# A change to a kernel

A Trainium2 kernel in raw Bass. Each change is traced through the code before it is run; then its result is given, and at the end why.

## The inputs

From the reference program:

~~~python
D_MODEL = 1024
BATCH = 1
SEQ = 1024
DEPTH = 2
N_A = DEPTH // 2
N_B = DEPTH - N_A
RET_HEADS = 4
RET_QK_DIM = D_MODEL // RET_HEADS
RET_V_DIM = 2 * D_MODEL // RET_HEADS
RET_CHUNK = 128
ROPE_BASE = 10000.0
RET_IN_WIDTH = 2 * RET_HEADS * RET_QK_DIM + 2 * RET_HEADS * RET_V_DIM
FOX_HEADS = 16
FOX_HEAD_DIM = D_MODEL // FOX_HEADS
Q_BLOCK = 128
FORGET_BIAS_CENTER = 2.0
D_FF = 4 * D_MODEL
EPS = 1e-6
MAX_POS_OFFSET = 4096
kernel_name = "yoco_retention_forgetting_attention_adaln"
_drawn_inputs = setup_inputs
def setup_inputs(seed: int = 0) -> dict:
    key = jax.random.key(seed)
    ks = jax.random.split(key, 24)
    f32 = jnp.float32
    D = D_MODEL
    def w(k, shape, fan_in, s=1.0):
        return jax.random.normal(k, shape, f32) * (s * fan_in ** -0.5)
    def gain(k, shape):
        return 1.0 + 0.02 * jax.random.normal(k, shape, f32)
    x = jax.random.normal(ks[0], (BATCH, SEQ, D), f32)
    c = jax.random.normal(ks[1], (BATCH, D), f32)
    offset = jax.random.randint(ks[2], (BATCH, 1), 0, MAX_POS_OFFSET, dtype=jnp.int32)
    positions = offset + jnp.arange(SEQ, dtype=jnp.int32)[None, :]
    return {
        "x": x,
        "c": c,
        "positions": positions,
        "norm_mix_gain": gain(ks[3], (DEPTH, D)),
        "norm_mlp_gain": gain(ks[4], (DEPTH, D)),
        "w_ada": w(ks[5], (DEPTH, D, 6 * D), D, 0.5),
        "b_ada": 0.02 * jax.random.normal(ks[6], (DEPTH, 6 * D), f32),
        "w_mlp_in": w(ks[7], (DEPTH, D, D_FF), D),
        "w_mlp_out": w(ks[8], (DEPTH, D_FF, D), D_FF),
        "ret_w_in": w(ks[9], (N_A, D, RET_IN_WIDTH), D),
        "ret_norm_gain": gain(ks[10], (N_A, RET_HEADS, RET_V_DIM)),
        "ret_w_out": w(ks[11], (N_A, RET_HEADS * RET_V_DIM, D), RET_HEADS * RET_V_DIM),
        "kv_norm_gain": gain(ks[12], (D,)),
        "kv_w_ada": w(ks[13], (D, 2 * D), D, 0.5),
        "kv_b_ada": 0.02 * jax.random.normal(ks[14], (2 * D,), f32),
        "kv_w": w(ks[15], (D, 2 * D + FOX_HEADS), D),
        "forget_bias": FORGET_BIAS_CENTER + 0.1 * jax.random.normal(ks[16], (FOX_HEADS,), f32),
        "k_norm_gain": gain(ks[17], (FOX_HEAD_DIM,)),
        "fox_w_in": w(ks[18], (N_B, D, 2 * D), D),
        "q_norm_gain": gain(ks[19], (N_B, FOX_HEAD_DIM)),
        "fox_w_out": w(ks[20], (N_B, D, D), D),
    }
def setup_inputs(seed=0):
    import zlib
    import numpy as np
    out = dict(_drawn_inputs(seed))
    spreads = {}
    factors = {'norm_mix_gain': 7.494,
     'norm_mlp_gain': 4.746,
     'ret_norm_gain': 8.0,
     'kv_norm_gain': 31.413,
     'kv_b_ada': 8.0,
     'forget_bias': 8.0,
     'k_norm_gain': 32.922,
     'q_norm_gain': 32.906}
    for name, (base, spread) in spreads.items():
        noise = np.random.default_rng([zlib.crc32(name.encode()), seed]).standard_normal(out[name].shape)
        drawn = base * np.exp(spread * noise) if base else spread * noise
        out[name] = __import__('jax').numpy.asarray(drawn.astype(out[name].dtype))
    for name, factor in factors.items():
        out[name] = (out[name] * factor).astype(out[name].dtype)
    return out
~~~

## The kernel

This version passes the check below. Parts that the changes do not touch are left out, as marked.

~~~python
from contextlib import ExitStack
import numpy as np
import concourse.bass as bass
from concourse import mybir
ALU = mybir.AluOpType
ACT = mybir.ActivationFunctionType
AX = mybir.AxisListType
F32 = mybir.dt.float32
F32R = mybir.dt.float32r
BF16 = mybir.dt.bfloat16
I32 = mybir.dt.int32
P = 128
D = 1024
S = 1024
KT = D // P
HALF = 512
RET_HEADS = 4
RET_DK = D // RET_HEADS
# ... lines 19 to 41 left out
class Tally:
    def __init__(self, sem):
        self.sem, self.n, self.run = sem, 0, 0
    def add(self, ins):
# ... lines 46 to 57 left out
def build(nc, x, vec_a, vec_b, forget_bias, positions, w_ada, kv_w_ada, w_mlp_in, w_mlp_out, ret_w_in,
          ret_w_out, kv_w, fox_w_in, fox_w_out, ret_decay, out):
    with ExitStack() as ctx:
        def sem(name):
            return ctx.enter_context(nc.semaphore(name))
        def sb(name, shape, dt=F32):
            return ctx.enter_context(nc.sbuf_tensor(name, shape, dt))
        def region(nbytes, *layouts):
            base, sets = nc.sbuf_base, []
            for layout in layouts:
                with ExitStack() as scope:
                    sets.append([scope.enter_context(nc.sbuf_tensor(n, s, d)) for n, s, d in layout])
                    assert nc.sbuf_base - base <= nbytes + 64, (layout[0][0], nc.sbuf_base - base)
            sb(f"region_of_{layouts[0][0][0]}", [P, nbytes // 4])
# ... lines 72 to 78 stand in the diff
             ("rg", [P, VT, S], F32), ("rdec", [P, 388], F32), ("qdec", [P, 260], F32),
             ("rs", [P, 2, 384], F32), ("k_tok", [P, 2, HALF], F32), ("qd", [P, 2, 768], F32)],
            [("q1", [P, 3, S], F32R), ("k1", [P, 3, S], F32R), ("q2", [P, 3, S], F32R), ("k2", [P, 3, S], F32R),
# ... lines 82 to 91 stand in the diff
            [("z_hi", [P, 4, S], F32R), ("z_lo", [P, 4, S], F32R)],
            [("stage", [P, 6, S], F32), ("cosT", [P, S], F32), ("sinT", [P, S], F32)],
            [("under_stage", [P, 6, S], F32), ("wf", [P, KT, P], F32R)],
# ... lines 95 to 97 left out
            [("above_sq", [P, 4, S], F32), ("sq_low", [P, 2, S], F32R)])
        w_raw = sb("w_raw", [P, 2, 2048])
        w_hi = sb("w_hi", [P, 2, 2048], F32R)
# ... lines 101 to 107 stand in the diff
        one_col = sb("one_col", [P, 1])
        ident_b = sb("ident_b", [P, P], BF16)
        mask_b = sb("mask_b", [P, P], BF16)
        ada = sb("ada", [P, 112])
# ... lines 112 to 118 left out
        x_sums = sb("x_sums", [P, 8])
        f_bias = sb("f_bias", [FOX_HEADS, 1])
        chunk_decay = sb("chunk_decay", [P, 1])
        rstd = low_tiles[:, 0, :]
# ... lines 123 to 130 stand in the diff
        y_ret = misc[:, 0:2, :].rearrange("p a (b n) -> p (a b) n", n=HALF)
        y_sq = misc[:, 2, :].rearrange("p (b n) -> p b n", n=HALF)
        z_ret = misc[:, 3, :].rearrange("p (b n) -> p b n", n=HALF)
        rstd_ret = misc[:, 4, 0:HALF]
# ... lines 135 to 153 left out
        def half(hf):
            return slice(hf * HALF, (hf + 1) * HALF)
# ... lines 156 to 165 left out
        def scratch(name, shape):
            return nc.dram_tensor(name, shape, F32, kind="Internal").ap()
        qk_s = scratch("qk_s", (16, P, S))
        g_s = scratch("g_s", (16, P, S))
        v_s = scratch("v_s", (S, 2 * D))
        fk_hi_s, fk_lo_s = scratch("fk_hi_s", (8, P, S)), scratch("fk_lo_s", (8, P, S))
# ... lines 172 to 178 stand in the diff
        stage_dma = [sem(f"stage_dma{i}") for i in range(8)]
        w_loaded = [sem(f"w_loaded{i}") for i in range(2)]
        ada_first_loaded = [sem(f"ada_first_loaded{i}") for i in range(8)]
# ... lines 182 to 184 left out
        w_begun = sem("w_begun")
        a_full, a_free = sem("a_full"), sem("a_free")
# ... lines 187 to 199 left out
        z_ready, z_hi_done, z_lo_done = sem("z_ready"), sem("z_hi_done"), sem("z_lo_done")
# ... lines 201 to 219 left out
        s_full, s_read, max_split_done, max_loaded = (
            sem("s_full"), sem("s_read"), sem("max_split_done"), sem("max_loaded"))
        st_full, exp_done, pv_done = sem("st_full"), sem("exp_done"), sem("pv_done")
# ... lines 223 to 232 stand in the diff
        z_last_loaded = sem("z_last_loaded")
        C = 2 * P
        KT_BANK = (7, 4, 5)
        fox_blocks = [(hf, b, max(P * b, HALF * hf), HALF * (hf + 1) - max(P * b, HALF * hf))
# ... lines 237 to 268 left out
        xin = [stage[:, t, :] for t in range(6)] + [w_raw[:, 1, 0:S], low_tiles[:, 0, :]]
        squared = misc[:, 0:2, :]
        T_SLOT = 4
        ADA_PIECES = ((0, 2), (2, 4), (4, 5), (5, 6), (6, 7), (7, 8))
# ... lines 273 to 295 stand in the diff
            for e in pieces_of[n][:-1]:
                n_mid += 1
                mid_of[e] = n_mid
            for m in range(4):
                for at in ADDS[i]:
                    before = tile_adds.get((at, m), 0)
# ... lines 302 to 305 left out
        def ring_a(t, slot):
            if slot == RING_X:
                return xa_hi[:] if t is w_hi else xa_lo[:]
            return t[:, slot // 2, slot % 2 * S:slot % 2 * S + S]
        def ring_b(t, slot):
# ... lines 311 to 326 stand in the diff
                eng.wait_ge(o_full, layer * 4 * NP + 4 * n + 4)
            else:
                eng.wait_ge(piece_used, layer * N_MID + mid_of[e])
        block = ctx.enter_context(nc.Block())
        @block.sync
        def _(sp):
# ... lines 333 to 335 left out
            def load_pair(p, slot, src, first=False):
                if not first:
                    sp.wait_ge(lo_done, p - 1)
                dst = w_raw[:, slot, :].rearrange("p (k m) -> p k m", k=src.shape[1])
                sp.dma_start(dst, src).then_inc(w_loaded[slot], 16)
# ... lines 341 to 382 left out
            def mlp_loads(base, layer):
                with sp.Fori(0, 8) as s:
# ... lines 385 to 444 stand in the diff
            with sp.Fori(0, 2) as i:
                for j in range(2):
                    load_pair(i * 2 + (W_FK + j), j, in_pair(kv_w, i * 512 + 256 * j))
            with sp.Fori(0, 2) as i:
# ... lines 449 to 453 left out
            def save_max(h):
                sp.wait_ge(s_read, h * 9 + 9)
                for n in range(2):
                    row = fox_tiles(h)[2][68 + n:69 + n, :].bitcast(F32)
                    sp.dma_start(row, max_rows[8 * n:8 * n + 8, :]).then_inc(max_loaded, 16)
            for g in range(2):
                for j in range(2):
                    load_pair(g * 2 + (W_FOX + j), j, out_pair(fox_w_out, g * 512, j))
                for h in range(9) if g == 0 else range(9, FOX_HEADS):
                    if h == 0:
                        sp.wait_ge(h_part_free, 1)
                        for dst, src in head_parts(1)[:4]:
                            sp.dma_start(dst, src).then_inc(second_qk_loaded, 16)
                    save_max(h)
            mlp_loads(W_MLP1, 1)
            for t in range(8):
                if t in (5, 7):
                    sp.wait_ge(out_copied, t // 2 - 1)
                else:
                    sp.wait_ge(a_free, A_OUT + (t if t < 5 else 5) + 1)
# ... lines 474 to 476 left out
        def _(pool):
            pool.dma_start(misc[:, 3, :].bitcast(I32), positions.partition_broadcast(P)).then_inc(pos_loaded, 16)
# ... lines 479 to 506 left out
            def sum_squares(a):
                for hf in range(2):
                    squares_before, sums_before = 16 * a - 8 + 8 * hf, 13 * (a - 1) + 7 * hf
                    for k in range(1, 8 - hf):
# ... lines 511 to 513 left out
                        before = squared[:, 0, half(hf)] if k == 1 else rstd[:, half(hf)]
# ... lines 515 to 534 left out
            for dst, src in ((rk_first[:], qk_s[8:10, :, 0:HALF].rearrange("a p n -> p a n")),
                             (rq_first[:], qk_s[0:2, :, 0:HALF].rearrange("a p n -> p a n")),
                             (rv_first[:], v_s[0:HALF, 0:RET_DV].rearrange("(b p) n -> p b n", p=P))):
                pool.dma_start(dst, src).then_inc(ret_first_loaded, 16)
# ... lines 539 to 558 left out
            for dst, src in ((rq[:, :, upper], qk_s[0:2, :, upper].rearrange("a p n -> p a n")),
                             (rk[:, :, upper], qk_s[8:10, :, upper].rearrange("a p n -> p a n")),
                             (rv[:, 4:8, :], v_s[upper, 0:RET_DV].rearrange("(b p) n -> p b n", p=P))):
                pool.dma_start(dst, src).then_inc(ret_second_loaded, 16)
# ... lines 563 to 565 left out
            with pool.Fori(1, RET_HEADS) as h:
                wait_run(d_full, h * 16 - 15)
                load_head(h)
                wait_run(y_used, h * 8)
# ... lines 570 to 617 stand in the diff
            def spill_heads(hi_s, lo_s, u_base):
                with pool.Fori(0, 2) as i:
# ... lines 620 to 629 left out
            for dst, at, row in ((gate_k_s, 0, f_hi_row), (gate_k_s, 1, f_lo_row), (gate_k_s, 2, plus_row),
# ... lines 631 to 633 left out
                pool.dma_start(dst[:, at, :], row).then_inc(f_saved, 16)
            spill_heads(fq_hi_s, fq_lo_s, 8)
            def load_qk(h, done, first=0):
                for dst, src in head_parts(h)[first:]:
                    pool.dma_start(dst, src).then_inc(done, 16)
            def load_v(h):
                at = h % 2 * 64
                rows = fv_s.rearrange("(b p) n -> p b n", p=P)[:, :, h * 64:h * 64 + 64]
                dst, done = (fv_first, first_v_loaded) if h == 0 else (fv[:, h % 2], fox_v_loaded[h % 2])
                pool.dma_start(dst[:, :, at:at + 64], rows).then_inc(done, 16)
# ... lines 644 to 682 left out
        def _(act):
            def log_and_exp():
                nc.scalar.preload_act_table_set("natural_log_exp_and_others")
            def prep(p, slot, first=False):
                act.wait_ge(w_loaded[slot], (p // 2) * 16 + 16 if isinstance(p, int) else p * 8 + (16 - 8 * slot))
                if not first:
                    act.wait_ge(w_begun, p)
                nc.scalar.activation(w_hi[:, slot, :], w_raw[:, slot, :], ACT.Copy).then_inc(hi_done, 1)
            def square(a, hf, k, d_end):
                act.wait_ge(d_free, d_end - 16 + 8 * hf + k + 2)
                if k >= 2:
                    act.wait_ge(sq_used, 13 * (a - 1) + 7 * hf + max(k - 2, 1))
                nc.scalar.activation(squared[:, k % 2, half(hf)], xT[:, k, half(hf)], ACT.Square)\
                  .then_inc(sq_ready, 1)
# ... lines 697 to 783 left out
            def ret_head(h, first=False):
                decay = rdec_first if first else rdec
                def keys(c):
                    act.wait_ge(kt_full, h * 3 + c + 1)
                    for b in range(2):
                        part, at = slice(b * C, b * C + C), 384 - P * b
# ... lines 790 to 794 left out
                def square(hf, v):
                    if v >= 2:
                        act.wait_ge(ysq_added, h * 6 + (3 * hf + 1))
                    if hf == 0:
                        act.wait_ge(y_copied, h * 8 + (v + 1))
                    nc.scalar.activation(y_sq[:, v % 2, :], y_ret[:, v, :] if hf == 0 else bank[v], ACT.Square)\
                      .then_inc(y_squared, 1)
                def root(hf):
                    sums = bank[7 if hf else 4]
# ... lines 804 to 808 left out
                def z_high(hf):
                    for v in range(VT):
                        act.wait_ge(z_ready, h * 8 + (4 * hf + v + 1))
                        nc.scalar.activation(z_hi[:, v, hf * HALF:(hf + 1) * HALF], z_ret[:, v % 2, :], ACT.Copy)\
                          .then_inc(z_hi_done, 1)
                keys(0)
                prep(h * 2 + (W_RET + 1), 1)
                for d in range(2):
                    act.wait_ge(kv_full, h * 6 + d + 1)
                    nc.scalar.activation(ret_state[:, d, :], bank[6 + d], ACT.Copy).then_inc(first_state_done, 1)
# ... lines 819 to 843 left out
            def mlp(layer, w_base, a_base, ready_base, z_base):
                def slice_(s, fin=False):
                    for j in range(4):
                        if j == 0:
                            prep(s * 2 + (w_base + 1), 1)
                        if j == 2 and not fin:
                            prep(s * 2 + (w_base + 2), 0)
                        act.wait_ge(a_full, s * 4 + (a_base + j + 1))
# ... lines 852 to 898 stand in the diff
            def head_norm_phase(trips, w_base, a_base, slot_base, u_base, between=None):
                def evac_head(i, j):
                    evac(i * 4 + a_base, j, (a_base + j) % 2, i * 16 + slot_base)
                def head_squares(i, j):
                    act.wait_ge(a_free, i * 4 + (a_base + j + 1))
# ... lines 904 to 912 left out
                def head_high(i, j):
# ... lines 914 to 916 left out
                    nc.scalar.activation(qk_hi[:, j % 2, :], stage[:, j, :], ACT.Copy).then_inc(qk_hi_done, 1)
# ... lines 918 to 977 left out
            def inverse_sum(h, n):
                sums = slice(64 - 64 * (h % 2), 128 - 64 * (h % 2))
# ... lines 980 to 986 left out
            def z_high(pr, n):
                cols = slice(HALF * n, HALF * (n + 1))
                act.wait_ge(y_gated, pr * 4 + n + 3)
                nc.scalar.activation(z_hi[:, pr % 4, cols], y_fox[:, cols], ACT.Copy).then_inc(z_hi_done, 1)
# ... lines 991 to 1013 left out
        def _(dve):
            step = Tally(dve_step)
            TT, TS, STT = nc.vector.tensor_tensor, nc.vector.tensor_scalar, nc.vector.scalar_tensor_tensor
# ... lines 1017 to 1019 left out
            def prep(p, slot):
                dve.wait_ge(hi_done, p + 1)
                TT(w_lo[:, slot, :], w_raw[:, slot, :], w_hi[:, slot, :].bitcast(F32), ALU.subtract)\
                    .then_inc(lo_done, 1)
# ... lines 1024 to 1200 left out
            def ret_head(h, add, first=False):
# ... lines 1202 to 1236 left out
                def z_low(hf, v):
                    cols = slice(hf * HALF, (hf + 1) * HALF)
                    n = h * 8 + (4 * hf + v + 1)
                    dve.wait_ge(z_hi_done, n)
                    TT(z_lo[:, v, cols], z_ret[:, v % 2, :], z_hi[:, v, cols].bitcast(F32), ALU.subtract)\
                        .then_inc(z_lo_done, 1)
                def add_squares(hf, v):
# ... lines 1244 to 1246 left out
                    before = y_sq[:, 0, :] if v == 1 else y_acc
# ... lines 1248 to 1280 left out
            def whole_head(h, first=False):
                def add(q):
# ... lines 1283 to 1291 left out
                whole_head(h)
            step.end(RET_HEADS - 2)
# ... lines 1294 to 1325 stand in the diff
                        dve.wait_ge(o_full, layer * 4 * NP + 4 * n + m + 1)
                        for (mh, th), before, _ in adds_of[n, m]:
                            if before:
                                dve.wait_ge(o_read, layer * N_ADD + before)
                            f = 4 * mh + m
                            x_half = xT[:, f, half(th)]
                            STT(out=x_half, in0=bank[at + m], scalar=ada[:, gate + f:gate + f + 1],
                                in1=x_half, op0=ALU.mult, op1=ALU.add).then_inc(o_read, 1)
# ... lines 1334 to 1353 stand in the diff
            next_input(2, 2, 0, D_FOX, ADA0 + 40, RING_MLP, W_FK, ADAKV + 8, KV_G)
            def head_norms(trips, w_base, a_base, u_base, gain_at, tiles_free, between=None):
                def apply(u, j):
                    dve.wait_ge(hrstd_done, u + (j + 1))
                    STT(out=stage[:, j, :], in0=stage[:, j, :], scalar=vec[:, gain_at:gain_at + 1],
                        in1=stage[:, T_SLOT + j % 2, :], op0=ALU.mult, op1=ALU.mult).then_inc(hn_done, 1)
                def low(u, j):
                    dve.wait_ge(qk_hi_done, u + (j + 1))
                    TT(stage[:, j, :], stage[:, j, :], qk_hi[:, j % 2, :].bitcast(F32), ALU.subtract)\
                        .then_inc(qk_lo_done, 1)
                def split_squares(u, j):
# ... lines 1365 to 1367 left out
                    TT(sq_low[:, j % 2, :], stage[:, T_SLOT + j % 2, :], sq_high[:, j % 2, :].bitcast(F32),
                       ALU.subtract).then_inc(hsq_low_done, 1)
# ... lines 1370 to 1435 left out
            def y_gate(h, n):
                cols = slice(HALF * n, HALF * (n + 1))
                mine, sums = (slice(64 * p, 64 * p + 64) for p in (h % 2, 1 - h % 2))
# ... lines 1439 to 1447 left out
            def z_low(pr, n):
                cols = slice(HALF * n, HALF * (n + 1))
                dve.wait_ge(z_hi_done, Z_FOX + pr * 2 + n + 1)
                TT(z_lo[:, pr % 4, cols], y_fox[:, cols], z_hi[:, pr % 4, cols].bitcast(F32), ALU.subtract)\
                    .then_inc(z_lo_done, 1)
# ... lines 1453 to 1512 left out
        def _(pe):
# ... lines 1514 to 1528 left out
            def in_unit(p, slot, u, a_job, a_par):
                if u == 0:
                    pe.wait_ge(lo_done, p + 1)
                pe.wait_ge(a_free, a_job - 1)
                outs = (bank[2 * a_par], bank[2 * a_par + 1])
                for k in range(KT):
                    split_product(outs, in_part(w_hi, slot, u, k), in_part(w_lo, slot, u, k), h_hi, h_lo, k,
                                  KT - 1, w_begun if (u == 0 and k == 0) else None, a_full)
# ... lines 1537 to 1694 left out
            def ret_head(h, after=None, first=False):
                def of(c):
                    return (rq_first, rk_first, rv_first) if first and c < 2 else (rq, rk, rv)
                def turn(c):
# ... lines 1699 to 1705 left out
                    for b in range(2):
                        for d in range(2):
                            tokens, at = slice((2 * c + b) * P, (2 * c + b + 1) * P), b * C + d * P
# ... lines 1709 to 1712 left out
                def score(c):
# ... lines 1714 to 1721 left out
                    q, k, _ = of(c)
# ... lines 1723 to 1740 left out
                def inside(c):
# ... lines 1742 to 1744 left out
                    v, at = of(c)[2], C * (c % 2)
# ... lines 1746 to 1752 left out
                def across(c):
# ... lines 1754 to 1758 left out
                    at = C * (c % 2)
# ... lines 1760 to 1784 left out
                def z_ready(hf, k):
# ... lines 1786 to 1792 left out
                out_halves(h * 2 + W_RET, h * 16 + D_RET, RING_RET, 1, z_ready, then, begun=True)
            ret_head(0, first=True)
            with pe.Fori(1, RET_HEADS - 1) as h:
# ... lines 1796 to 1803 stand in the diff
                    i, at = P_OF[n][1], (n + 1) % 2 * 4
                    for e in pieces_of[n]:
                        slot = ring_of[e][0]
                        pe.wait_ge(ring_a_lo, layer * NE + e + 1)
                        pe.wait_ge(ring_b_lo, layer * NE + e + 1)
                        for k in range(2):
# ... lines 1810 to 1812 left out
                            for m in range(4):
# ... lines 1814 to 1823 left out
                                if last:
                                    mm.then_inc(o_full, 1)
# ... lines 1826 to 1832 stand in the diff
                for n in range(NP):
                    if n == 1:
                        pe.wait_ge(a_free, a_base + 32)
# ... lines 1836 to 1840 left out
                pe.wait_ge(o_read, layer * N_ADD + adds_of[NP - 2, 3][-1][2])
                out_halves(w_base + 16, d_base, RING_MLP, 0, lambda hf, k: pe.wait_ge(z_lo_done, z_base + k + 1), then)
# ... lines 1843 to 1860 left out
            pe.wait_ge(a_free, A_FF - 1)
# ... lines 1862 to 1872 left out
            def score_tile(h, t):
# ... lines 1874 to 1887 left out
                dst, mine, w = score_pair(h, t), slice(i * P, (i + 1) * P), P * (i + 1)
# ... lines 1889 to 1900 left out
            def logits(h, n):
# ... lines 1902 to 1908 left out
                dst, keys, cols = bank[4 + e % 2][:, 0:w], slice(b * P, (b + 1) * P), slice(q0, q0 + w)
# ... lines 1910 to 2002 left out
    half = RET_DK // 2
# ... lines 2004 to 2030 left out
~~~

## The check

Each version is built for the chip and then run in the instruction-level simulator with its race detector on. The run must end, and the outputs must be finite and agree with the reference within bounds. A version can fail by a data race, a semaphore race, a deadlock, NaN or inf, wrong values, a read of memory that it has not written, or a refusal by the build. The simulator fills memory that was never written with NaN and refuses most reads of bytes that still belong to an earlier tile.

## Change 1, to the kernel above

~~~diff
--- before.py
+++ after.py
@@ -72,7 +72,7 @@
             return sets
         xT = sb("xT", [P, KT, S])
         ((h_hi, h_lo), (rq, rk, rv, rg, rdec, qdec, rs, k_tok, qd), (q1, k1, q2, k2, fv, fog, row_mask), (out_stage,),
-         (ada_first,), (z_raw, a_raw), (_, xb_hi, _, xb_lo, _, xa_lo, _, xa_hi)) = region(
+         (ada_first,), (a_bufs,), (_, xa_hi, _, xa_lo)) = region(
             64 * 1024,
             [("h_hi", [P, KT, S], F32R), ("h_lo", [P, KT, S], F32R)],
             [("rq", [P, 2, S], F32), ("rk", [P, 2, S], F32), ("rv", [P, 8, RET_DV], F32),
@@ -82,10 +82,9 @@
              ("fv", [P, 2, 8, P], F32), ("fog", [P, S], F32), ("row_mask", [P, S], BF16)],
             [("out_stage", [P, 8, S], F32)],
             [("ada_first", [P, 2 * KT, S], F32)],
-            [("z_raw", [P, 6, 4 * HALF], F32), ("a_raw", [P, 2, 4 * HALF], F32)],
-            [("below_xb_hi", [P, S], F32), ("xb_hi", [P, S], F32R), ("below_xb_lo", [P, S], F32), ("xb_lo", [P, S], F32R),
-             ("below_xa_lo", [P, 9, S], F32), ("xa_lo", [P, S], F32R), ("below_xa_hi", [P, S], F32),
-             ("xa_hi", [P, S], F32R)])
+            [("a_bufs", [P, 4, 8 * HALF], F32)],
+            [("below_xa_hi", [P, 7, S], F32), ("xa_hi", [P, S], F32R), ("below_xa_lo", [P, 7, S], F32),
+             ("xa_lo", [P, S], F32R)])
         (z_hi, z_lo), (stage, cosT, sinT), (_, wf), (_, q2_first, k2_first), (
             _, rq_first, rk_first, rv_first), (_, sq_low) = region(
             32 * 1024,
@@ -101,7 +100,8 @@
         w_lo = sb("w_lo", [P, 2, 2048], F32R)
         (misc,), (sq_high,), (q1_first, k1_first) = region(
             20 * 1024, [("misc", [P, 5, S], F32)], [("sq_high", [P, 2, S], F32R)], [("q1_first", [P, S], F32R), ("k1_first", [P, S], F32R)])
-        low_tiles = sb("low_tiles", [P, 2, S])
+        (low_tiles,), (xb_hi, xb_lo) = region(
+            8 * 1024, [("low_tiles", [P, 2, S], F32)], [("xb_hi", [P, S], F32R), ("xb_lo", [P, S], F32R)])
         ident = sb("ident", [P, P])
         mean_all = sb("mean_all", [P, P])
         mean_head = sb("mean_head", [P, P], F32R)
@@ -123,8 +123,9 @@
         ada_row = misc[0:1, 4, :]
         rows_a, rows_b = low_tiles[0:112, 1, 0:P], low_tiles[0:67, 1, P:2 * P]
         wf_raw = low_tiles[:, 1, 2 * P:3 * P].rearrange("p (k n) -> p k n", n=FOX_HEADS)
-        relu_out = misc[:, 2:4, :]
-        sq_out = misc[:, 0:2, :]
+        relu_out = low_tiles[:]
+        t_stage = misc[:, 0:4, :].rearrange("p a (b n) -> p (a b) n", n=HALF)
+        z_tail = misc[:, 0:4, :]
         ada_raw = misc[:, 0:2, :]
         ada_acc = misc[:, 2, :]
         ada_rest = misc[:, 3, :]
@@ -172,7 +173,7 @@
         fq_hi_s, fq_lo_s = scratch("fq_hi_s", (8, P, S)), scratch("fq_lo_s", (8, P, S))
         og_s = scratch("og_s", (8, P, S))
         fv_s = scratch("fv_s", (S, D))
-        z_s = scratch("z_s", (32, P, S))
+        t_s, z_s = scratch("t_s", (7, 14, P, HALF)), scratch("z_s", (4, P, S))
         gate_k_s, gate_q_s = scratch("gate_k_s", (FOX_HEADS, 6, S)), scratch("gate_q_s", (FOX_HEADS, 4, S))
         const_step, const_ready, mean_ready = sem("const_step"), sem("const_ready"), sem("mean_ready")
         small_loaded, pos_loaded, wf_loaded = sem("small_loaded"), sem("pos_loaded"), sem("wf_loaded")
@@ -223,10 +224,10 @@
         log_done, inv_done, y_read, y_gated = sem("log_done"), sem("inv_done"), sem("y_read"), sem("y_gated")
         ones_set, row_mask_set = sem("ones_set"), sem("row_mask_set")
         out_copied, out_done = sem("out_copied"), sem("out_done")
-        z_spilled = [sem(f"z_spilled{i}") for i in range(2)]
-        blk_a_loaded = [sem(f"blk_a_loaded{i}") for i in range(4)]
-        blk_b_loaded = [sem(f"blk_b_loaded{i}") for i in range(4)]
-        sum_a_done, sum_b_done = sem("sum_a_done"), sem("sum_b_done")
+        t_spilled, z_spilled, t_done = sem("t_spilled"), sem("z_spilled"), sem("t_done")
+        blk_a_loaded = [[sem(f"blk_a_loaded{i}_{j}") for j in range(2)] for i in range(4)]
+        piece_b_loaded = [sem(f"piece_b_loaded{i}") for i in range(5)]
+        sum_a_done = sem("sum_a_done")
         ring_a_hi, ring_a_lo = sem("ring_a_hi"), sem("ring_a_lo")
         ring_b_hi, ring_b_lo = sem("ring_b_hi"), sem("ring_b_lo")
         piece_used, o_full, o_read = sem("piece_used"), sem("o_full"), sem("o_read")
@@ -273,23 +274,27 @@
         ROW_PIECES = 2
         LAST_OG_ORDER, LAST_OG_FREE = (1, 4, 7, 2, 0, 3, 5, 6), 4
         V_ORDER, FV_ORDER = (0, 1, 2, 3, 4, 5, 6, 7), (2, 3, 4, 5, 6, 7, 0, 1)
-        SLABS = (4, 4, 4, 2)
+        SLABS = (8, 6)
         NS, NP = len(SLABS), 7 * len(SLABS)
         P_OF = [(b, i) for b in range(NS) for i in range(7)]
         ADDS = (((0, 0),), ((0, 0),), ((0, 1),), ((1, 1),), ((1, 0), (1, 1)), ((0, 1),), ((1, 0),))
         RING_X = 4
-        ring_of, pieces_of, holder = [], [], {}
+        ring_of, pieces_of, holder, src_of, src_holder = [], [], {}, [], {}
         for b, kh in enumerate(SLABS):
             for i in range(7):
                 mine = []
-                for _ in range(kh // 2):
+                for part in range(kh // 2):
                     e = len(ring_of)
-                    slot = e % 4 if kh == 4 else (RING_X, 2, 3, 0, 1, 2, 3)[i]
+                    slot = e % 4 if b == 0 else RING_X if (i, part) == (0, 0) else (e - 1) % 4
                     ring_of.append((slot, holder.get(slot)))
                     holder[slot] = e
+                    src = 4 if e < 4 else e % 4
+                    src_of.append((src, src_holder.get(src), sum(t == src for t, _, _ in src_of) + 1))
+                    src_holder[src] = e
                     mine.append(e)
                 pieces_of.append(mine)
         NE = len(ring_of)
+        SRC_LOADS = [sum(t == src for t, _, _ in src_of) for src in range(5)]
         prod_of = {e: n for n, mine in enumerate(pieces_of) for e in mine}
         mid_of, adds_of, tile_adds, n_mid, n_add = {}, {}, {}, 0, 0
         for n, (b, i) in enumerate(P_OF):
@@ -311,16 +316,17 @@
             if slot == RING_X:
                 return xb_hi[:] if t is z_hi else xb_lo[:]
             return t[:, slot, :]
-        z_last = [z_raw[:, 2 + k, S:] for k in range(4)]
-        def blk_a(n):
-            return (w_raw[:, 0, :], w_raw[:, 1, :], a_raw[:, 0, :], a_raw[:, 1, :],
-                    misc[:, 0:2, :].rearrange("p a n -> p (a n)"), misc[:, 2:4, :].rearrange("p a n -> p (a n)"))[n]
-        def blk_b(b, n):
-            return low_tiles[:].rearrange("p a n -> p (a n)") if (b, n) == (0, 0) else z_raw[:, n, :]
-        PROD_A, PROD_B = (0, 1, 5, 4, 2, 1, 3), (0, 2, 5, 4, 1, 3, 2)
-        SUM_A, SUM_B = {2: 2, 3: 1, 4: 3, 5: 4}, {2: 2, 3: 1, 4: 3, 6: 4}
+        blk_a = [w_raw[:].rearrange("p a n -> p (a n)")] + [a_bufs[:, n, :] for n in (1, 0, 2, 3)]
+        z_last = [a_bufs[:, 3, k * S:k * S + S] for k in range(4)]
+        A11, A12, A21, A22, S1 = range(5)
+        PROD_A = (A11, A12, A11, S1, A21, A12, A22)
+        SUMS = ((S1, A21, A22, ALU.add), (A21, A11, A21, ALU.subtract), (A11, S1, A11, ALU.subtract),
+                (A12, A12, A11, ALU.subtract))
+        SUM_OF = {3: 0, 4: 1, 2: 2, 5: 3}
         def split_done(layer, b, i):
             return layer * NE + pieces_of[b * 7 + i][-1] + 1
+        def sums_done(layer, b, n, x):
+            return layer * 4 * sum(SLABS) // 2 + 4 * sum(SLABS[:b]) // 2 + n * (SLABS[b] // 2) + x + 1
         def wait_piece_free(eng, layer, e):
             n = prod_of[e]
             if e == pieces_of[n][-1]:
@@ -385,60 +391,66 @@
                     for j in range(2):
                         load_pair(s * 2 + (base + j), j, in_pair(w_mlp_in[layer], s * 512 + 256 * j))
                 a_end = (A_MLP0, A_MLP1)[layer] + 32
-                def load_a(b, n):
+                def load_a(b, n, parts=(0, 1)):
                     kh, mh, kp = SLABS[b], n // 2, n % 2
-                    row = (8 * b + kh * kp) * P
-                    src = w_mlp_out[layer][row:row + kh * P, mh * HALF:mh * HALF + HALF]
-                    sp.dma_start(blk_a(n)[:, 0:kh * HALF].rearrange("p (k n) -> p k n", k=kh),
-                                 src.rearrange("(k p) n -> p k n", p=P)).then_inc(blk_a_loaded[n], 16)
-                def load_b(b, n):
-                    kh, kp, th = SLABS[b], n // 2, n % 2
-                    kt = 8 * b + kh * kp
-                    for i in range(2):
-                        sp.wait_ge(z_spilled[i], layer * 256 + 16 * ((kt + kh) // 2))
-                    src = z_s[kt:kt + kh, :, half(th)]
-                    sp.dma_start(blk_b(b, n)[:, 0:kh * HALF].rearrange("p (k n) -> p k n", k=kh),
-                                 src.rearrange("k p n -> p k n")).then_inc(blk_b_loaded[n], 16)
+                    row, each = (0, 16)[b] * P, kh // 2
+                    src = w_mlp_out[layer][row:row + 2 * kh * P, mh * HALF:mh * HALF + HALF]
+                    src = src.rearrange("(k two p) n -> two p k n", two=2, p=P)[kp]
+                    for x in parts:
+                        dst = blk_a[n][:, x * each * HALF:(x + 1) * each * HALF].rearrange("p (k n) -> p k n", n=HALF)
+                        sp.dma_start(dst, src[:, x * each:x * each + each, :]).then_inc(blk_a_loaded[n][x], 16)
+                def load_b(e):
+                    n = prod_of[e]
+                    b, i = P_OF[n]
+                    src, before, _ = src_of[e]
+                    first = (0, 8)[b] + 2 * pieces_of[n].index(e)
+                    if before is not None:
+                        sp.wait_ge(ring_b_lo, layer * NE + before + 1)
+                    sp.dma_start(misc[:, src, :].rearrange("p (k n) -> p k n", n=HALF),
+                                 t_s[i, first:first + 2].rearrange("k p n -> p k n")).then_inc(piece_b_loaded[src], 16)
                 sp.wait_ge(xn_ready, 16 * (1, 4)[layer] + 16)
-                load_b(0, 0)
+                sp.wait_ge(t_spilled, layer * 224 + 128)
+                load_b(0)
                 sp.wait_ge(lo_done, base + 15)
-                load_a(0, 0)
+                load_a(0, A11, (0,))
+                load_b(1)
                 sp.wait_ge(lo_done, base + 16)
-                load_a(0, 1)
+                load_a(0, A11, (1,))
+                load_b(2)
+                load_b(3)
                 sp.wait_ge(a_full, a_end)
-                load_b(0, 2)
-                load_a(0, 2)
-                load_a(0, 3)
-                load_b(0, 1)
-                load_b(0, 3)
-                for b in range(1, NS):
-                    if b > 1:
-                        sp.wait_ge(sum_b_done, layer * 4 * NS + 4 * (b - 1) + 1)
-                        sp.wait_ge(ring_b_lo, split_done(layer, b - 1, 0))
-                    load_b(b, 0)
-                    sp.wait_ge(sum_a_done, layer * 4 * NS + 4 * (b - 1) + 3)
-                    sp.wait_ge(ring_a_lo, split_done(layer, b - 1, 0))
-                    load_a(b, 0)
-                    sp.wait_ge(ring_b_lo, split_done(layer, b - 1, 4))
-                    load_b(b, 1)
-                    sp.wait_ge(ring_a_lo, split_done(layer, b - 1, 4))
-                    load_a(b, 2)
-                    sp.wait_ge(ring_b_lo, split_done(layer, b - 1, 5))
-                    load_b(b, 3)
-                    sp.wait_ge(ring_a_lo, split_done(layer, b - 1, 5))
-                    load_a(b, 1)
-                    sp.wait_ge(ring_b_lo, split_done(layer, b - 1, 6))
-                    load_b(b, 2)
-                    sp.wait_ge(ring_a_lo, split_done(layer, b - 1, 6))
-                    load_a(b, 3)
-                for i in range(2):
-                    sp.wait_ge(z_spilled[i], layer * 256 + 256)
+                load_a(0, A12, (0,))
+                sp.wait_ge(t_spilled, layer * 224 + 224)
+                sp.wait_ge(z_spilled, layer * 64 + 64)
+                load_b(4)
+                load_b(5)
+                load_a(0, A12, (1,))
+                load_a(0, A21)
+                load_a(0, A22)
+                for n in range(1, NP):
+                    b, i = P_OF[n]
+                    for e in pieces_of[n]:
+                        if e >= 6:
+                            load_b(e)
+                    if b:
+                        continue
+                    if i == 3:
+                        sp.wait_ge(sum_a_done, sums_done(layer, b, 3, SLABS[b] // 2 - 1))
+                        sp.wait_ge(ring_a_lo, split_done(layer, b, 2))
+                        load_a(1, A11)
+                    if i == 5:
+                        sp.wait_ge(ring_a_lo, split_done(layer, b, 4))
+                        load_a(1, A21)
+                    if i == 6:
+                        sp.wait_ge(ring_a_lo, split_done(layer, b, 5))
+                        load_a(1, A12)
+                        sp.wait_ge(ring_a_lo, split_done(layer, b, 6))
+                        load_a(1, A22)
+                sp.wait_ge(ring_a_lo, split_done(layer, 1, 3))
+                sp.wait_ge(o_full, layer * 4 * NP + 4 * 8)
                 for k in range(4):
-                    sp.dma_start(z_last[k], z_s[28 + k]).then_inc(z_last_loaded, 16)
-                sp.wait_ge(sum_a_done, layer * 4 * NS + 4 * NS)
-                sp.wait_ge(ring_a_lo, split_done(layer, NS - 1, 0))
+                    sp.dma_start(z_last[k], z_s[k]).then_inc(z_last_loaded, 16)
                 load_pair(base + 16, 0, out_pair(w_mlp_out[layer], 28 * P, 0))
-                sp.wait_ge(ring_a_lo, split_done(layer, NS - 1, 5))
                 load_pair(base + 17, 1, out_pair(w_mlp_out[layer], 28 * P, 1), first=True)
             mlp_loads(W_MLP0, 0)
             sp.dma_start(wf_raw, in_w(kv_w)[:, :, 2 * D:2 * D + FOX_HEADS]).then_inc(wf_loaded, 16)
@@ -570,48 +582,14 @@
                 load_gate(h)
             def mlp(layer):
                 ready = (Z_MLP0, ZR_MLP1)[layer]
-                with pool.Fori(0, 8) as s:
-                    for j in range(4):
-                        pool.wait_ge(const_ready, 3)
-                        pool.wait_ge(z_ready, s * 4 + (ready + j + 1))
-                        pool.dma_start(z_s[bass.ds(s * 4 + j, 1)].rearrange("a p n -> p (a n)"), sq_out[:, j % 2, :])\
-                            .then_inc(z_spilled[j % 2], 16)
-                for i in range(2):
-                    pool.wait_ge(z_spilled[i], layer * 256 + 256)
-                for b, kh in enumerate(SLABS):
-                    w, at = kh * HALF, layer * 4 * NS + 4 * b
-                    def sum_a(n, out, x, y, op):
-                        nc.gpsimd.tensor_tensor(blk_a(out)[:, 0:w], blk_a(x)[:, 0:w], blk_a(y)[:, 0:w], op)\
-                            .then_inc(sum_a_done, 1)
-                    def sum_b(n, out, x, y):
-                        nc.gpsimd.tensor_tensor(blk_b(b, out)[:, 0:w], blk_b(b, x)[:, 0:w], blk_b(b, y)[:, 0:w],
-                                                ALU.subtract).then_inc(sum_b_done, 1)
-                    def loaded(sems, n):
-                        pool.wait_ge(sems[n], 16 * (layer * NS + b + 1))
-                    loaded(blk_b_loaded, 0)
-                    loaded(blk_b_loaded, 1)
-                    if b:
-                        pool.wait_ge(ring_b_lo, split_done(layer, b - 1, 3))
-                    sum_b(1, 4, 1, 0)
-                    loaded(blk_a_loaded, 2)
-                    loaded(blk_a_loaded, 3)
-                    if b:
-                        pool.wait_ge(ring_a_lo, split_done(layer, b - 1, 3))
-                    sum_a(1, 4, 2, 3, ALU.add)
-                    loaded(blk_b_loaded, 3)
-                    pool.wait_ge(sum_b_done, at + 1)
-                    sum_b(2, 5, 3, 4)
-                    loaded(blk_a_loaded, 0)
-                    pool.wait_ge(sum_a_done, at + 1)
-                    sum_a(2, 5, 4, 0, ALU.subtract)
-                    sum_b(3, 1, 3, 1)
-                    sum_a(3, 2, 0, 2, ALU.subtract)
-                    pool.wait_ge(ring_a_lo, split_done(layer, b, 1))
-                    pool.wait_ge(sum_a_done, at + 2)
-                    sum_a(4, 1, 1, 5, ALU.subtract)
-                    pool.wait_ge(ring_b_lo, split_done(layer, b, 1))
-                    pool.wait_ge(sum_b_done, at + 2)
-                    sum_b(4, 2, 2, 5)
+                with pool.Fori(0, 14) as i:
+                    pool.wait_ge(const_ready, 3)
+                    pool.wait_ge(t_done, i * 4 + (layer * 56 + 4))
+                    pool.dma_start(t_s[:, bass.ds(i, 1)].rearrange("t a p n -> p t (a n)"), t_stage[:, 0:7, :])\
+                        .then_inc(t_spilled, 16)
+                for k in range(4):
+                    pool.wait_ge(z_ready, ready + 28 + k + 1)
+                    pool.dma_start(z_s[k], z_tail[:, k, :]).then_inc(z_spilled, 16)
             sum_squares(1)
             mlp(0)
             sum_squares(2)
@@ -852,47 +830,44 @@
                         act.wait_ge(z_ready, s * 4 + (ready_base + j - 1))
                         nc.scalar.activation(relu_out[:, j % 2, :], pair[(a_base + j) % 2], ACT.Relu)\
                           .then_inc(a_free, 1)
-                        if fin and j == 2:
-                            act.wait_ge(w_begun, w_base + 16)
-                            high(0)
                 with act.Fori(0, 7) as s:
                     slice_(s)
-                def high(n):
+                def high(e):
+                    n = prod_of[e]
                     b, i = P_OF[n]
-                    for x, e in enumerate(pieces_of[n]):
-                        slot, before = ring_of[e]
-                        cols = slice(x * S, x * S + S)
-                        if before is not None:
-                            wait_piece_free(act, layer, before)
-                        elif slot == RING_X:
-                            act.wait_ge(ring_a_lo, split_done(layer, b - 1, 6))
-                            act.wait_ge(ring_b_lo, split_done(layer, b - 1, 6))
-                        if i in SUM_A:
-                            act.wait_ge(sum_a_done, layer * 4 * NS + 4 * b + SUM_A[i])
-                        else:
-                            act.wait_ge(blk_a_loaded[PROD_A[i]], 16 * (layer * NS + b + 1))
-                        nc.scalar.activation(ring_a(w_hi, slot), blk_a(PROD_A[i])[:, cols], ACT.Copy)\
-                          .then_inc(ring_a_hi, 1)
-                        if i in SUM_B:
-                            act.wait_ge(sum_b_done, layer * 4 * NS + 4 * b + SUM_B[i])
-                        else:
-                            act.wait_ge(blk_b_loaded[PROD_B[i]], 16 * (layer * NS + b + 1))
-                        nc.scalar.activation(ring_b(z_hi, slot), blk_b(b, PROD_B[i])[:, cols], ACT.Copy)\
-                          .then_inc(ring_b_hi, 1)
+                    x = pieces_of[n].index(e)
+                    cols = slice(x * S, x * S + S)
+                    slot, before = ring_of[e]
+                    if before is not None:
+                        wait_piece_free(act, layer, before)
+                    elif slot == RING_X:
+                        act.wait_ge(ring_a_lo, split_done(layer, 0, 4))
+                    if i in SUM_OF:
+                        act.wait_ge(sum_a_done, sums_done(layer, b, SUM_OF[i], x))
+                    else:
+                        for each in range(2):
+                            if each == 0 or (x + 1) * 2 > SLABS[b] // 2:
+                                act.wait_ge(blk_a_loaded[PROD_A[i]][each], layer * 32 + b * 16 + 16)
+                    nc.scalar.activation(ring_a(w_hi, slot), blk_a[PROD_A[i]][:, cols], ACT.Copy)\
+                      .then_inc(ring_a_hi, 1)
+                    src, _, nth = src_of[e]
+                    act.wait_ge(piece_b_loaded[src], 16 * (layer * SRC_LOADS[src] + nth))
+                    nc.scalar.activation(ring_b(z_hi, slot), misc[:, src, :], ACT.Copy).then_inc(ring_b_hi, 1)
                 def z_high(k):
                     act.wait_ge(z_last_loaded, layer * 64 + 64)
                     wait_piece_free(act, layer, holder[k])
                     nc.scalar.activation(z_hi[:, k, :], z_last[k], ACT.Copy).then_inc(z_hi_done, 1)
                 slice_(7, fin=True)
+                act.wait_ge(w_begun, w_base + 16)
+                high(0)
+                high(1)
                 act.wait_ge(a_full, a_base + 32)
-                for n in range(1, NP):
-                    high(n)
+                for e in range(2, NE):
+                    high(e)
                 wait_piece_free(act, layer, holder[1])
                 prep(w_base + 16, 0, first=True)
-                z_high(0)
-                z_high(1)
-                z_high(2)
-                z_high(3)
+                for k in range(4):
+                    z_high(k)
                 prep(w_base + 17, 1, first=True)
             mlp(0, W_MLP0, A_MLP0, Z_MLP0, Z_MLP0)
             next_input(2, 2, D_FOX, W_FK)
@@ -1294,32 +1269,60 @@
             ret_head(RET_HEADS - 1, lambda q: add_job(D_MLP0 - 16, q, ADA0 + 16, RING_RET))
             next_input(1, 1, 5, D_MLP0, ADA0 + 16, RING_RET, W_MLP0, ADA0 + 32, MLP_G)
             def mlp(layer, w_base, a_base, z_base, ready_base, gate):
+                def square(s, j, out):
+                    dve.wait_ge(a_free, s * 4 + (a_base + j + 1))
+                    src = relu_out[:, j % 2, :]
+                    if len(out.shape) == 3:
+                        src = src.rearrange("p (b n) -> p b n", n=HALF)
+                    TT(out, src, src, ALU.mult).then_inc(z_ready, 1)
+                def block_sums(i):
+                    at = i * 4 + layer * 56
+                    dve.wait_ge(z_ready, i * 2 + (ready_base + 2))
+                    for n, (out, x, y) in enumerate(((3, 7, 0), (4, 5, 7), (2, 5, 3), (6, 1, 2))):
+                        if n >= 2:
+                            dve.wait_ge(t_done, at + (1 if n == 2 else 3))
+                        TT(t_stage[:, out, :], t_stage[:, x, :], t_stage[:, y, :], ALU.subtract).then_inc(t_done, 1)
                 def slice_(s, fin=False):
                     for j in range(4):
                         if j == 0:
                             prep(s * 2 + (w_base + 1), 1)
                         if j == 2 and not fin:
                             prep(s * 2 + (w_base + 2), 0)
-                        dve.wait_ge(a_free, s * 4 + (a_base + j + 1))
-                        dve.wait_ge(z_spilled[j % 2], s * 32 + (layer * 256 + 16 * (j // 2)))
-                        TT(sq_out[:, j % 2, :], relu_out[:, j % 2, :], relu_out[:, j % 2, :], ALU.mult)\
-                            .then_inc(z_ready, 1)
-                        if fin and j == 2:
-                            low(0)
+                        if fin:
+                            if j == 0:
+                                dve.wait_ge(t_spilled, layer * 224 + 224)
+                            square(s, j, z_tail[:, j, :])
+                            continue
+                        if j % 2 == 0:
+                            dve.wait_ge(t_spilled, s * 32 + (layer * 224 + 8 * j))
+                        square(s, j, t_stage[:, 1:6:4, :] if j % 2 else t_stage[:, 0:8:7, :])
+                        if j % 2:
+                            block_sums(s * 2 + j // 2)
                 with dve.Fori(0, 7) as s:
                     slice_(s)
-                def low(n, which=(0, 1)):
+                slice_(7, fin=True)
+                def low(e):
+                    n = prod_of[e]
                     b, i = P_OF[n]
-                    for x, e in enumerate(pieces_of[n]):
-                        if x not in which:
-                            continue
-                        slot, cols = ring_of[e][0], slice(x * S, x * S + S)
-                        dve.wait_ge(ring_a_hi, layer * NE + e + 1)
-                        TT(ring_a(w_lo, slot), blk_a(PROD_A[i])[:, cols], ring_a(w_hi, slot).bitcast(F32),
-                           ALU.subtract).then_inc(ring_a_lo, 1)
-                        dve.wait_ge(ring_b_hi, layer * NE + e + 1)
-                        TT(ring_b(z_lo, slot), blk_b(b, PROD_B[i])[:, cols], ring_b(z_hi, slot).bitcast(F32),
-                           ALU.subtract).then_inc(ring_b_lo, 1)
+                    x = pieces_of[n].index(e)
+                    slot, cols = ring_of[e][0], slice(x * S, x * S + S)
+                    dve.wait_ge(ring_a_hi, layer * NE + e + 1)
+                    TT(ring_a(w_lo, slot), blk_a[PROD_A[i]][:, cols], ring_a(w_hi, slot).bitcast(F32),
+                       ALU.subtract).then_inc(ring_a_lo, 1)
+                    dve.wait_ge(ring_b_hi, layer * NE + e + 1)
+                    TT(ring_b(z_lo, slot), misc[:, src_of[e][0], :], ring_b(z_hi, slot).bitcast(F32),
+                       ALU.subtract).then_inc(ring_b_lo, 1)
+                def sums(b, n):
+                    out, p, q, op = SUMS[n]
+                    if n == 0:
+                        for m in (A21, A22):
+                            for each in range(2):
+                                dve.wait_ge(blk_a_loaded[m][each], layer * 32 + b * 16 + 16)
+                    else:
+                        dve.wait_ge(sum_a_done, sums_done(layer, b, {1: 0, 2: 1, 3: 2}[n], SLABS[b] // 2 - 1))
+                    for x in range(SLABS[b] // 2):
+                        cols = slice(x * S, x * S + S)
+                        TT(blk_a[out][:, cols], blk_a[p][:, cols], blk_a[q][:, cols], op).then_inc(sum_a_done, 1)
                 def add_product(n):
                     at = (n + 1) % 2 * 4
                     for m in range(4):
@@ -1334,20 +1337,22 @@
                 def z_low(k):
                     dve.wait_ge(z_hi_done, z_base + k + 1)
                     TT(z_lo[:, k, :], z_last[k], z_hi[:, k, :].bitcast(F32), ALU.subtract).then_inc(z_lo_done, 1)
-                slice_(7, fin=True)
-                low(1)
-                for n in range(NP):
-                    if n + 2 < NP:
-                        low(n + 2, (0,))
-                    add_product(n)
-                    if n + 2 < NP:
-                        low(n + 2, (1,))
-                    if n == NP - 2:
-                        prep(w_base + 16, 0)
-                        z_low(0)
-                        z_low(1)
-                        z_low(2)
-                z_low(3)
+                for n, (b, i) in enumerate(P_OF):
+                    for x, e in enumerate(pieces_of[n]):
+                        low(e)
+                        if (i, x) == (1, 0):
+                            sums(b, 0)
+                            sums(b, 1)
+                    if n:
+                        add_product(n - 1)
+                    if i == 1:
+                        sums(b, 2)
+                        sums(b, 3)
+                prep(w_base + 16, 0)
+                for k in range(4):
+                    if k == 3:
+                        add_product(NP - 1)
+                    z_low(k)
                 prep(w_base + 17, 1)
                 dve.wait_ge(o_read, layer * N_ADD + N_ADD)
             mlp(0, W_MLP0, A_MLP0, Z_MLP0, Z_MLP0, ADA0 + 40)
@@ -1796,8 +1801,12 @@
                 ret_head(h)
             ret_head(RET_HEADS - 1, sums_after(1))
             def mlp(layer, w_base, a_base, d_base, z_base, b, between, after):
-                def slice_(s, between=None):
-                    in_two_units(s * 2 + w_base, 0, s * 4 + a_base, a_base % 2, b, between)
+                def slice_(s, between=None, two=False):
+                    if two:
+                        in_two_units(s * 2 + w_base, 0, s * 4 + a_base, a_base % 2, b, between)
+                    else:
+                        for j in (0, 1):
+                            in_unit(s * 2 + w_base, 0, j, s * 4 + (a_base + j), (a_base + j) % 2)
                     for j in (2, 3):
                         in_unit(s * 2 + (w_base + 1), 1, j % 2, s * 4 + (a_base + j), (a_base + j) % 2)
                 def product(n):
@@ -1826,7 +1835,7 @@
                                 elif k == 1 and m == 3:
                                     mm.then_inc(piece_used, 1)
                 pe.wait_ge(d_free, d_base)
-                slice_(0, between)
+                slice_(0, between, two=True)
                 with pe.Fori(1, 8) as s:
                     slice_(s)
                 pe.wait_ge(d_free, d_base + 1)
~~~

### Trace

1. Hunks in diff order.
- Region 1: `z_raw`, `a_raw` and the `xb` tiles become `a_bufs` [P,4,4096]; `xa_hi` and `xa_lo` sit after seven S-wide tiles each.
- `low_tiles` becomes an 8 KiB region shared with `xb_hi`, `xb_lo`.
- `relu_out` moves to `low_tiles`; `t_stage` and `z_tail` use `misc[:,0:4]`.
- DRAM `t_s` (7,14,P,512) is new, and `z_s` shrinks to 4.
- Semaphores `t_spilled`, `z_spilled`, `t_done`, `blk_a_loaded[5 uses→4][2]`, `piece_b_loaded[5]` are new or reshaped.
- Tables: `SLABS=(8,6)`, ring slots, `src_of`, `SUMS`, `SUM_OF`.
- SP loads, the Pool spill loop, ACT `high`, DVE `square`/`block_sums`/`low`/`sums` and their order, and PE `slice_` change.

2. Space. `a_bufs` is 4·4096·4 = 65536 bytes; the xa layout is 16·4096 = 65536; both fit. `xb_hi`+`xb_lo` is 8192 bytes. The first region unpacks seven layouts and seven are given. SBUF growth is negligible. Semaphores: 12 go and 17 come, net +5; the total cannot be formed from the printed lines.

3. Algebra. A square writes `t_stage` slots 0 and 7 (`0:8:7`) for even j and 1 and 5 (`1:6:4`) for odd j: B11, B12, B21, B22. The sums give 3=B12-B11, 4=B22-B12, 2=B22-slot3, 6=B21-slot2. Product i reads `t_s[i]`: B11, B21, T2, T1, T3, B22, B21-T2. The old `PROD_B` (0,2,5,4,1,3,2) gives that same list. On the A side, S1=A21+A22, A21=A11-A21, A11=S1-A11, A12=A12-A11; `PROD_A` and `SUM_OF` {3:0,4:1,2:2,5:3} match. The `ADDS` table is unchanged.

4. Do A and B pair the same k tiles? B pairs tile 2q with 2q+1. `"(k two p) n -> two p k n"` with `kp` takes tiles 2k+kp from row 0 (16 tiles) or 16·P (12 tiles). Piece x covers pairs 2x and 2x+1 on both sides; `first` is 0..6 for b=0 and 8,10,12 for b=1. The tail is tiles 28..31, at row `28 * P`. They agree.

5. Spill loop. At i=0 Pool waits `t_done` 4; at i=7, 32; at i=13, 56. DVE waits `s*32 + 8*j`: s=0 j=2 needs 16, and s=6 j=2 needs 208 = 13 spills. One DMA is in flight at a time, so each count means landed data, as the Trainium skill's DMA page requires. In `block_sums` slot 3 is read after `at+1` and slot 2 after `at+3`; the squares are awaited by `z_ready` i·2+2. The tail's j=0 waits 224 before `z_tail` overwrites the stage. `z_spilled` has four DMAs in flight, but its only wait is for all 64.

6. PE slices. `in_unit` for j=0,1 waits `lo_done p+1` at u=0 and `a_free a_job-1`, increments `w_begun` once and uses pair `(a_base+j)%2`, the one ACT reads. `prep(p)` needs `w_begun p`, met by the start of pair p-1. No count shifts.

7. Is `relu_out` free of `rstd`? ACT writes `low_tiles` only after `a_full`, which needs complete `h` products made after normalization; the second buffer turns on `z_ready j-1`. The left-out lines of `next_input` hold the `rstd` reads, and they feed `h`.

8. Early pieces. `load_b(0)` uses `misc[:,4]` after `t_spilled` 128, i.e. pairs 0..7, exactly what e=0..3 read. `load_a(0, A11, (0,))` fills `w_raw` slot 0 after `lo_done base+15`, and part 1 follows `base+16`. `high(0)`, `high(1)` use `w_hi[:,0]` after `w_begun w_base+16`; slots 2 and 3 wait for `a_full a_base+32`. Could SP stall before A12? `load_b(3)` waits for `low(2)`, which needs `high(2)`, A11 part 1 (already issued) and `load_b(2)`, which needs only `low(1)`. No cycle. `load_b(4)` overwrites `misc[:,0]` only after `z_spilled` 64.

9. A buffers. A12, in h_hi's upper half, and the later loads follow `a_full a_end`. For b=0, `(x+1)*2 > 4` makes x=2,3 wait for part 1; for b=1, `>3` makes x=1,2 wait for it, where x=1 straddles 1536. Sum 1 reads A11 after `low(3)`, whose ACT copy saw both parts. Sums 2 and 3 come after all `low` of product 1, so in-place writes meet no ACT reader. `sums_done` totals 16+12 = 28 per layer, and `4*14//2` is 28.

10. Ring tile X, e=28. `xa_hi` lies on bytes 28–32 KiB, which is A12's fourth quarter, last read by e=23. The stated wait is only `split_done(layer, 0, 4)` = 20. Can ACT overwrite it while `low(23)` reads? ACT first runs `high(27)`, slot 3, before=23, the last piece of product 5: it waits `o_full` 24, and PE had waited `ring_a_lo` 24. Ordered. `xa_lo` lies on S1's fourth quarter, whose reads finished at e=15 and on DVE itself. b=1 fills 3072 columns, so neither is overlaid. `xb` is `low_tiles`, free after the last squares.

11. Reloads for b=1. A11 waits for sum 3 and split 2; A21 for split 4; A12 for split 5; A22 for split 6. `load_b` waits for the source's former `ring_b_lo`. DVE order: low(n) all, add(n-1). PE product n needs add(n-2), done before low(n+1). No deadlock there; `sums(1,0)` needs A22, issued once `low(27)` is done.

12. Ending. NE=49; holders are 45,46,47,48 for slots 0..3. `prep(w_base+16)` waits for e=46, covering slots 0 and 1; `prep(w_base+17)` follows `z_high(3)`, which waits `o_full` 56. `z_last` covers buffer 3 including `xa_lo`: SP waits `o_full` 32 (product 7, the X piece) and split (1,3), S1's last reader. `w_raw` slot 0 was A11, last read by product 2. Product 13 sits in banks 0–3, like product 27 before it, so the PE's wait on `NP - 2` still guards banks 4–7. `wf_raw` then lands on `xb_lo`, also after `o_full` 32.

13. Layer 1. Bases 56, 224, 64, 32, 28 and `SRC_LOADS` scale with the trips; the loads of `t_s` and `z_s` were consumed before the next spill through ACT, DVE and PE.

14. Weighing. No fault was found. The riskiest new access is `xa_hi` over A12, closed by `high(27)`'s `wait_piece_free`. Residual risk lies in left-out users of `misc` and `low_tiles`, the semaphore total and the 4-D spill pattern. The forecast is a pass.

Verdict before the run: it passes the check (chance of passing: 82 in 100).

### Result

The version passed the check. It also gave the right result on a Trainium2 chip.

## Why change 1 passed

A near version failed with a semaphore race:

~~~text
SemaphoreRace: Activation (I-2460) waits for semaphore $230 blk_a_loaded1 >= 16, which can be met by SP (I-449) (incremented it to 16) and also by SP (I-454) (incremented it to 32): on hardware the wait may pass after either.
~~~

From that version to this one:

~~~diff
--- before.py
+++ after.py
@@ -226,5 +226,5 @@
         out_copied, out_done = sem("out_copied"), sem("out_done")
         t_spilled, z_spilled, t_done = sem("t_spilled"), sem("z_spilled"), sem("t_done")
-        blk_a_loaded = [sem(f"blk_a_loaded{i}") for i in range(4)]
+        blk_a_loaded = [[sem(f"blk_a_loaded{i}_{j}") for j in range(2)] for i in range(4)]
         piece_b_loaded = [sem(f"piece_b_loaded{i}") for i in range(5)]
         sum_a_done = sem("sum_a_done")
@@ -399,5 +399,5 @@
                     for x in parts:
                         dst = blk_a[n][:, x * each * HALF:(x + 1) * each * HALF].rearrange("p (k n) -> p k n", n=HALF)
-                        sp.dma_start(dst, src[:, x * each:x * each + each, :]).then_inc(blk_a_loaded[n], 16)
+                        sp.dma_start(dst, src[:, x * each:x * each + each, :]).then_inc(blk_a_loaded[n][x], 16)
                 def load_b(e):
                     n = prod_of[e]
@@ -846,5 +846,7 @@
                         act.wait_ge(sum_a_done, sums_done(layer, b, SUM_OF[i], x))
                     else:
-                        act.wait_ge(blk_a_loaded[PROD_A[i]], layer * 64 + b * 32 + (16 if x < SLABS[b] // 4 else 32))
+                        for each in range(2):
+                            if each == 0 or (x + 1) * 2 > SLABS[b] // 2:
+                                act.wait_ge(blk_a_loaded[PROD_A[i]][each], layer * 32 + b * 16 + 16)
                     nc.scalar.activation(ring_a(w_hi, slot), blk_a[PROD_A[i]][:, cols], ACT.Copy)\
                       .then_inc(ring_a_hi, 1)
@@ -1315,5 +1317,6 @@
                     if n == 0:
                         for m in (A21, A22):
-                            dve.wait_ge(blk_a_loaded[m], layer * 64 + b * 32 + 32)
+                            for each in range(2):
+                                dve.wait_ge(blk_a_loaded[m][each], layer * 32 + b * 16 + 16)
                     else:
                         dve.wait_ge(sum_a_done, sums_done(layer, b, {1: 0, 2: 1, 3: 2}[n], SLABS[b] // 2 - 1))
~~~

The easiest place to break is the split load of each A block. `load_a` issues two DMAs, and SP does not wait for part 0 to land before issuing part 1, except for `A11` in slab 0: there `load_b(1)` stands between the parts and waits for `low(0)`, whose ACT copy has already waited for part 0. For `A12`, part 0 is followed by two spill waits, `load_b(4)`, `load_b(5)` and then part 1.

The near version gave both parts `blk_a_loaded[n]`, and ACT waited for 16 when `x < SLABS[b] // 4`. The message names Activation (I-2460), whose `blk_a_loaded1 >= 16` can be met by SP (I-449) or SP (I-454). These are likely parts 0 and 1 of `A12`. The Trainium skill's DMA page gives the rule: with two DMAs in flight on one semaphore, engine completions of the later one can fill the count of the earlier.

Here `.then_inc(blk_a_loaded[n][x], 16)` gives each part its own semaphore. ACT waits for `layer * 32 + b * 16 + 16` on part 0, and on part 1 when `(x + 1) * 2 > SLABS[b] // 2`: x=2,3 in slab 0, x=1,2 in slab 1. DVE waits for both parts of `A21` and `A22` before sum 0.

The next increment of each semaphore is a slab-1 load, issued only after `ring_a_lo` shows that the slab-0 readers have passed their waits. So each count has one source.

The trace in hindsight. The forecast was right. 

Step 9 comes closest to the deciding place: it checks which pieces wait for part 1, including x=1 across column 1536. It never asks whether parts 0 and 1 could meet each other's waits, which is the near version's fault. Step 5 applies the full-count rule to `t_spilled` and `z_spilled` only, and `piece_b_loaded` is not checked for reuse. Step 14 names `xa_hi` over `A12` as the riskiest access; its closure at `high(27)` holds, but no near run tests it.

Step 7 rests on left-out `next_input` lines. The pass settles the doubts of step 14: other users of `misc` and `low_tiles`, the semaphore total and the spill pattern. The stated chip run gave the right result too.

To carry over. When a change splits one load into several DMAs that may be in flight together, check that each part awaited by itself has its own semaphore, and that every reader waits for each part its columns touch.
